# A change to a kernel

A Trainium2 kernel in raw Bass. Each change is traced through the code before it is run; then its result is given, and at the end why.

## The inputs

From the reference program:

~~~python
D_MODEL = 1024
BATCH = 1
SEQ = 512
DEPTH = 2
HEAD_DIM = 64
ATTN_W = D_MODEL // 2
N_Q_HEADS = ATTN_W // HEAD_DIM
N_KV_HEADS = N_Q_HEADS // 4
GQA_GROUP = N_Q_HEADS // N_KV_HEADS
KV_W = N_KV_HEADS * HEAD_DIM
CONV_W = D_MODEL // 4
CONV_HEADS = CONV_W // HEAD_DIM
CONV_K = 3
FFT_W = D_MODEL // 4
FFT_GROUP_DIM = 64
FFT_GROUPS = FFT_W // FFT_GROUP_DIM
MIX_W = ATTN_W + CONV_W + FFT_W
IN_SIZES = (ATTN_W, KV_W, KV_W, ATTN_W, CONV_W, CONV_W, CONV_W, CONV_W, FFT_W, FFT_W)
IN_W = sum(IN_SIZES)
GRID_W = 64
ROPE_THETA = 10000.0
ROPE_HALF = HEAD_DIM // 2
Q_BLOCK = 128
RMS_EPS = 1e-6
LN_EPS = 1e-5
DEEPNORM_ALPHA = (2 * DEPTH) ** 0.25
DEEPNORM_BETA = (8 * DEPTH) ** -0.25
ADA_SCALE = 0.1
N_EVEN = (DEPTH + 1) // 2
N_ODD = DEPTH // 2
D_FF = 2816
FFN_RES = 0.5
NORM_EPS = 1e-6
CHUNK = 64
CONV_W_2 = 4
GLA_HEADS = 4
GLA_DK = 64
GLA_DV = 128
GLA_LORA = 16
GLA_GATE_NORM = 16.0
GLA_QK = GLA_HEADS * GLA_DK
GLA_V = GLA_HEADS * GLA_DV
GDN_HEADS = 4
GDN_DK = 128
def setup_inputs(seed=0):
    out = dict(first_inputs(seed))
    for name, value in second_inputs(seed + 1).items():
        if name != "x":
            out[name + "_2"] = value
    return out
def setup_inputs(seed=0):
    import zlib
    import numpy as np
    out = dict(_drawn_inputs(seed))
    spreads = {}
    factors = {'b_ada': 4.133,
     'q_gain': 8.0,
     'k_gain': 8.0,
     'rwkv_a0_2': 3.509,
     'rwkv_k_k_2': 12.143,
     'rwkv_ln_w_2': 2.96,
     'rwkv_ln_b_2': 6.693,
     'lru_ba_2': 64.0,
     'lru_bx_2': 45.066,
     'lru_conv_b_2': 3.206}
    for name, (base, spread) in spreads.items():
        noise = np.random.default_rng([zlib.crc32(name.encode()), seed]).standard_normal(out[name].shape)
        drawn = base * np.exp(spread * noise) if base else spread * noise
        out[name] = __import__('jax').numpy.asarray(drawn.astype(out[name].dtype))
    for name, factor in factors.items():
        out[name] = (out[name] * factor).astype(out[name].dtype)
    return out
~~~

## The kernel

This version passes the check below. Parts that the changes do not touch are left out, as marked.

~~~python
from contextlib import ExitStack
import numpy as np
import concourse.bass as bass
from concourse import mybir
F32 = mybir.dt.float32
F32R = mybir.dt.float32r
ALU = mybir.AluOpType
ACT = mybir.ActivationFunctionType
AX_X = mybir.AxisListType.X
P = 128
D = 1024
T = 512
KT = D // P
TT = T // P
DEPTH = 2
ALPHA = (2 * DEPTH) ** 0.25
CH = 64
NCH = T // CH
D_FF = 2816
FT = D_FF // P
HALVES = (12, 10)
SLOTS = 4
SPLIT = 4
RING_BANKS = 6
LEAD = 3
UNIT = KT * P
LEVELS = 6
DECAY = float(np.exp(-0.5))
GA0, GC0, GF0, K0, Q0, V0, FU0, N_FIRST = 0, 4, 6, 8, 9, 13, 20, 22
CU, CC, CB = (14, 17), (15, 18), (16, 19)
# ... lines 31 to 37 stand in the diff
             *range(DRAW, DRAW + 4), *range(DZ, DZ + 4), *range(GG, GG + 4)]
EVEN_CONV = {**{U_DK + h: (4 + h, DK + h) for h in range(4)}, **{U_DQ + h: (h, DQ + h) for h in range(4)},
             **{U_DV + h: (8 + h, DV + h) for h in range(4)}}
U_SOLVE, U_STATE = 22, 25
GLR_ROW, DA_ROW, DB_ROW = 0, 32, 64
LX0, R0, RK0, RV0, WA0, GL0, N_ODD = 0, 0, 4, 8, 12, 13, 22
U_WA, U_K, U_V, U_GL, U_R, U_LY = 4, 5, 9, 13, 14, 18
SHIFTED = {U_WA: WA0, U_GL: GL0, **{U_K + j: RK0 + j for j in range(4)}, **{U_R + j: R0 + j for j in range(4)},
           **{U_V + j: RV0 + j for j in range(4)}}
STREAM = []
for _l in range(DEPTH):
    STREAM += [(f"first{_l}", N_FIRST, "k"), (f"firstout{_l}", KT, "k")]
for _i in range(DEPTH):
    for _j in range(2):
        for _q, _half in enumerate(HALVES):
            STREAM += [(f"ffn{_i}{_j}{_q}", 2 * _half, "k"), (f"down{_i}{_j}{_q}", 2 * KT, f"d{_q}")]
        if _j == 0:
            STREAM += [(f"mix{_i}", (N_EVEN, N_ODD)[_i % 2], "k"), (f"mixout{_i}", KT, "k")]
UNIT0, _n = {}, 0
for _name, _count, _kind in STREAM:
    UNIT0[_name] = _n
    _n += _count
N_UNITS = _n
IN_ARRAY, _m = {}, {"k": 0, "d0": 0, "d1": 0}
WIDTH = {"k": UNIT, "d0": HALVES[0] // 2 * P, "d1": HALVES[1] // 2 * P}
UNIT_WIDTH = []
for _name, _count, _kind in STREAM:
    IN_ARRAY[_name] = _m[_kind]
    _m[_kind] += _count
    UNIT_WIDTH += [WIDTH[_kind]] * _count
VECS = [("c", 8), ("bada", 48), ("qg", 2), ("kg", 2), ("cw", 12), ("lng", 16), ("lnb", 16),
        ("nw", 96), ("lorab", 2), ("glan", 1), ("gdnconv", 48), ("alog", 4), ("dtb", 4), ("gdnn", 1),
        ("mu", 14), ("w0", 4), ("a0", 4), ("kk", 4), ("ka", 4), ("rk", 4), ("lnw", 4), ("lnbb", 4),
        ("lconv", 16), ("lconvb", 4), ("lba", 4), ("lbx", 4), ("lam", 4),
        ("eps6", 1), ("eps5", 1), ("epsg", 1), ("one", 1)]
VCOL, _n = {}, 0
for _name, _count in VECS:
# ... lines 75 to 91 left out
def step_counter(name, sem, known, seen):
    count = [0]
    def signal(step=None):
# ... lines 95 to 98 left out
        return sem, 1
    def so_far():
        return sem, count[0]
    def done(*step):
        return sem, known.get((name, step if len(step) > 1 else step[0]), 1)
    return signal, so_far, done
def write_program(nc, known, x_in, w_k, w_d0, w_d1, w_shift, w_ada, c_in, vec_in, cst_in, small_in, dft_in, out):
    with ExitStack() as ctx:
        def sb(name, shape, dt=F32):
            return ctx.enter_context(nc.sbuf_tensor(name, shape, dt))
        def sem(name):
            return ctx.enter_context(nc.semaphore(name))
        X = sb("residual", [P, KT, T])
        with nc.sbuf_tensor("work", [P, 48, T], F32) as BIG:
            pass
        HID = sb("hidden", [P, 24, T], F32R)
        sb("outputs", [P, 8, T])
        H = sb("normed", [P, 2 * KT, T], F32R)
        RING = sb("ring", [P, SLOTS, UNIT])
        WH = sb("weights_high", [P, SPLIT, UNIT], F32R)
        WL = sb("weights_low", [P, SPLIT, UNIT], F32R)
        CST = sb("constants", [P, NC])
        VEC = sb("vectors", [P, NV])
        SMALL = sb("small_weights", [P, NS])
        GATE = sb("silu_gate", [P, 4, T])
        RSTD = sb("rstd", [P, 2, T])
        MOD = sb("modulation", [P, 2, 24])
        SHIFT = sb("bias_offset", [P, 2 + KT])
        STAT = sb("softmax_stats", [P, 4, 32])
        LRUV = sb("lru_vectors", [P, 16])
        STATE = sb("state", [P, 4 * P])
        NORM = sb("norm_columns", [P, 12])
        PS = [ctx.enter_context(nc.psum_tensor(f"bank{i}", [P, T], F32)) for i in range(8)]
        w_loaded = [sem(f"w_loaded{i}") for i in range(SLOTS)]
        unit_high = sem("unit_high")
        unit_split = sem("unit_split")
        unit_used = sem("unit_used")
        vectors_in = sem("vectors_in")
        start_in = sem("start_in")
        x_loaded = [sem(f"x_loaded{i}") for i in range(4)]
        shift_in = [sem(f"shift_in{i}") for i in range(4)]
# ... lines 140 to 146 stand in the diff
        out_stored = sem("out_stored")
        seen = {}
        pe_signal, pe_so_far, pe_done = step_counter("pe", sem("pe_steps"), known, seen)
        act_signal, act_so_far, act_done = step_counter("act", sem("act_steps"), known, seen)
        dve_signal, dve_so_far, dve_done = step_counter("dve", sem("dve_steps"), known, seen)
        def v(name, j=0):
            return VEC[:, VCOL[name] + j:VCOL[name] + j + 1]
        def cst(name, a=0, b=None):
            c, n = CCOL[name]
            return CST[:, c + a:c + (n if b is None else b)]
        def tile(i):
            return BIG[:, i, :]
        def by_tt(ap):
            return ap.rearrange("p (t c) -> p t c", t=TT)
        def by_chunk(ap):
            return ap.rearrange("p (n c) -> p n c", c=CH)
        def mask4(name):
            return cst(name).unsqueeze(1).broadcast_to([P, TT, P])
        def mask_chunks(name):
            return cst(name + "c").unsqueeze(1).broadcast_to([P, 4, CH])
        def compact(norm):
            return norm[0] in ("post", "pln") or norm == ("ln", 1) or norm[0] == "pre" and norm[1].startswith("mix")
        def col(tt, w=P):
            return slice(tt * w, tt * w + w)
        def loaded(u):
            return w_loaded[u % SLOTS], 16 * (u // SLOTS + 1)
        COUNT = {name: count for name, count, _ in STREAM}
        COPIED, n_copied = {}, 0
        for name, count, _ in STREAM:
            if name.startswith(("first", "mix")):
                COPIED[name] = n_copied
                n_copied += count
        def dense_bank(name, j):
            if name.startswith("firstout"):
                return PS[(1, 2, 3, 4, 5, 0)[j % 6]]
            if name == "mixout1":
                return PS[1 + j % 6]
            if name.startswith("first"):
                return PS[2 + j % 4] if j < FILLING else PS[6 + j % 2]
            if name == "mix1":
                return PS[j if j < RING_BANKS else (j - RING_BANKS) % 4]
            if name == "mixout0":
                return PS[(2, 0, 1, 5, 3, 4, 6, 2)[j]]
            if name == "mix0":
                return PS[j if j < RING_BANKS else (j - RING_BANKS) % 3]
            return PS[(COPIED[name] + j) % RING_BANKS]
        def raw(j):
            return (cst("cos"), cst("sin"))[j % 2]
        def cumulated(j):
            return (tile(12), tile(23), tile(22), cst("sel"))[j]
        def gelu_input(i):
            return (raw(U_LY), raw(U_LY + 1), cst("sel"), tile(12))[i]
        def gelu_square(i):
            return (STATE[:], tile(23))[i % 2]
        def lru_square(j):
            return (tile(26), tile(27), tile(13), STATE[:])[j]
        def probs(p, s):
            return GATE[:, s, :] if p % 2 else tile(22 + s)
        FFN_GROUPS = []
        for q, half in enumerate(HALVES):
            FFN_GROUPS += [("pair", q, p, w) for p in range(half) for w in range(2)]
            FFN_GROUPS += [("down", q, t, 0) for t in range(KT)]
        def ffn_group(kind, q, n, w=0):
            return FFN_GROUPS.index((kind, q, n, w))
        def ffn_bank(*group):
            return PS[ffn_group(*group) % RING_BANKS]
# ... lines 213 to 219 stand in the diff
            return VEC[:, VCOL[name]:VCOL[name] + 4]
        Y_FIRST = [Q0, Q0 + 1, Q0 + 2, Q0 + 3, CU[0], CU[1], FU0, FU0 + 1]
        OUT_ORDER = [4, 5, 0, 1, 2, 6, 7, 3]
        TURNED_BY_FT = [CC[0], CB[0]]
        Y_MIX = [[GV, GV + 1, GV + 2, GV + 3, DQ, DQ + 1, DQ + 2, DQ + 3], [44, 45, 46, 47, 0, 1, 2, 3]]
        GSQ = [tile(25), tile(26), tile(27), cst("sel")]
        def gla_state(j, c):
            return tile(28 + 2 * j + (c - 1) // 4)[:, col((c - 1) % 4)]
        GC_ROWS, FADE = [cst("cos"), cst("sin")], [cst("sel"), STATE[:]]
        LOWER, SCORE, STATE_KEPT = [tile(28), tile(29)], [tile(30), tile(31)], tile(27)
        DXS, DXT = [tile(25), tile(26)], [cst("cos"), cst("sin")]
        DNT, DNXS = [tile(9), tile(10)], [cst("sel"), STATE[:]]
        def small(i, n=16):
            return RSTD[:, 0, 32 + 16 * i:32 + 16 * i + n]
        C_A, C_E, C_BETA, C_G, C_GC, C_TOLAST, C_EGC, C_KDEC, C_KLEN, C_D, C_QLEN, C_LAST, C_GSD, C_GRSTD, C_RATE, C_FADE = (
            0, 1, 2, 3, 4, 5, 6, 7, 8, 9, 10, 11, 13, 14, 15, 16)
        C_KSQ, C_MS, C_SD, C_RSTD = 17, 18, 19, 20
        ROW_BANK = [PS[7], PS[5], PS[7], PS[4]]
        def by_tt_head(ap):
            return ap.rearrange("p (t h) -> p t h", t=TT)
        def two_tts(g, ap):
            return ap[:, 8 * g:8 * g + 8].unsqueeze(2).broadcast_to([P, 8, CH])
        def dhead(tt, h):
            return col(4 * (tt % 2) + h, CH)
        LORA_BANKS = ((4, 5), (4, 5), (6, 7), (4, 5))
        KEYED = [tile(i) for i in (32, 33, 34, 35)]
        Z = [tile(40), tile(41), cst("sin"), cst("sel")]
        XS, XT = [tile(12), tile(22)], [tile(23), cst("cos")]
        NT, NXS = [GATE[:, 0, :], GATE[:, 1, :]], [GATE[:, 2, :], GATE[:, 3, :]]
        TOKENS = ((8, 8), (28, 36), (4, 18), (24, 24))
        TOKEN_ORDER = (range(4), (1, 2, 3, 0))
        KEPT, ONE_LESS_KA = MOD[:, 0, :], MOD[:, 1, :]
        def by_head(ap):
            return ap.rearrange("p (h c) -> p h c", c=CH)
        def mask_heads(name):
            return cst(name + "c").unsqueeze(1).broadcast_to([P, 8, CH])
# ... lines 256 to 261 left out
        def _(sp):
# ... lines 263 to 270 left out
                if u >= SLOTS:
                    sp.wait_ge(unit_split, u - SLOTS + 1)
                sp.dma_start(RING[:, u % SLOTS:u % SLOTS + 1, 0:WIDTH[kind]],
                             views[kind][:, at:at + 1, :]).then_inc(w_loaded[u % SLOTS], 16)
            def shift_load(i):
                sp.dma_start(BIG[:, 32 + 4 * i:36 + 4 * i, :], w_shift[:, 4 * i:4 * i + 4, :]).then_inc(shift_in[i], 16)
            def scale_loads(a, b):
                for u in range(a, b):
                    sp.dma_start(scale_chunk(u), w_ada[0][:, 2 * u:2 * u + 2, :]).then_inc(scale_in[u], 16)
            sp.wait_ge(x_loaded[1], 16)
            shift_load(0)
            load(0, "k", 0)
            shift_load(1)
            load(1, "k", 1)
            sp.dma_start(BIG[:, 22:24, :], c_in).then_inc(c_copies_in, 16)
            load(2, "k", 2)
            scale_loads(0, 1)
            shift_load(2)
            scale_loads(1, 3)
            shift_load(3)
            scale_loads(3, KT)
            load(LEAD, "k", LEAD)
            sp.dma_start(CST[:, early:NC], cst_in[:, early:NC]).then_inc(consts_in, 16)
            sp.dma_start(SMALL[:], small_in).then_inc(consts_in, 16)
            for name, count, kind in STREAM:
                for j in range(count):
                    if UNIT0[name] + j >= SLOTS:
                        load(UNIT0[name] + j, kind, IN_ARRAY[name] + j)
            for k in range(KT):
                sp.wait_ge(*dve_done("x", "11", k))
                sp.dma_start(out[:, k, :], X[:, k, :]).then_inc(out_stored, 16)
            sp.wait_ge(out_stored, 16 * KT)
        @block.gpsimd
        def _(pool):
            pool.wait_ge(w_loaded[SLOTS - 1], 16)
            def modulation_loads(a, b):
# ... lines 307 to 324 stand in the diff
            def mm(o, lhsT, rhs, start=True, stop=True):
                return pe.matmul(o, lhsT, rhs, start=start, stop=stop, skip_group_check=True)
            def step(ins, *name):
                ins.then_inc(*pe_signal(name if len(name) > 1 else name[0]))
            def drain(ins):
                ins.then_inc(*pe_signal())
                pe.wait_ge(*pe_so_far())
            def shift_rows(side):
                for k in range(KT):
                    if k % 4 == 0:
                        pe.wait_ge(shift_in[2 * side + k // 4], 16)
                    ins = mm(PS[side][0:1, :], v("c", k), tile(32 + KT * side + k), start=(k == 0), stop=(k == KT - 1))
                step(ins, "modrow", side)
            def shift_columns(side):
                pe.wait_ge(*act_done("modrow", side))
                for u in range(4):
                    ins = mm(PS[7][:, 4 * side + u:4 * side + u + 1], GATE[0:1, 2 + side, col(u)], v("one")[0:1])
                step(ins, "mod", side)
            def product(o, wh, wl, h, low, start, stop):
                mm(o, wh, h, start=start, stop=False)
                mm(o, wh, low, start=False, stop=False)
                return mm(o, wl, h, start=False, stop=stop)
            def unit_product(u, o, hs, ls, at, n, count, midway=None):
                wh, wl = WH[:, u % SPLIT, :], WL[:, u % SPLIT, :]
                for k in range(n):
                    x = at + k
                    if midway and k == 4:
                        midway()
                    ins = product(o, wh[:, col(k)], wl[:, col(k)], hs(x), ls(x), x == 0, x == count - 1)
                ins.then_inc(unit_used, 1)
            def leading_units(u0, banks, name):
                for j in range(LEAD):
                    pe.wait_ge(unit_split, u0 + j + 1)
                for k in range(KT):
                    pe.wait_ge(*act_done("t", name, k))
                    for j in range(LEAD):
# ... lines 361 to 455 left out
            def first_block(l):
                name = f"first{l}"
# ... lines 458 to 496 left out
                def scores(p):
# ... lines 498 to 503 left out
                    if p >= 6 and p % 4 == 2:
                        pe.wait_ge(*dve_done("yattn", l, t - 1))
# ... lines 506 to 518 left out
                def values(t):
# ... lines 520 to 526 left out
                    step(ins, "attn", l, t)
# ... lines 528 to 608 left out
            def ffn(f):
# ... lines 610 to 619 left out
                for q, half in enumerate(HALVES):
                    u0 = UNIT0[f"ffn{f}{q}"]
                    first = 0
                    if q == 0:
                        leading_units(u0, [ffn_bank("pair", 0, j // 2, j % 2)[:] for j in range(LEAD)], f)
                        first = LEAD
                    for j in range(first, 2 * half):
# ... lines 627 to 648 left out
            def even_mixer():
# ... lines 650 to 780 left out
                def key_products():
                    for h in range(4):
                        pe.wait_ge(*act_done("dsilu", h))
                    for tt in range(TT):
# ... lines 785 to 790 left out
                        for c in (2 * tt, 2 * tt + 1):
                            r = CH * (c % 2)
                            for h in range(4):
                                ins = mm(PS[3 + tt][r:r + CH, col(h)].rearrange("p (x c) -> p x c", x=2),
                                         tile(DK + h)[:, col(c, CH)], BIG[:, DK + h:DK + h + 5:4, col(c, CH)])
# ... lines 796 to 1059 left out
            def rwkv():
                def matrices(tt):
                    if tt:
                        pe.wait_ge(*dve_done("rmasked", tt - 1))
                    for bank, left in ((0, 28), (2, 4)):
                        for j in range(4):
                            for c in (2 * tt, 2 * tt + 1):
                                r = CH * (c % 2)
                                for s in range(2):
                                    f = slice(CH * s, CH * s + CH)
                                    ins = mm(PS[bank + s][r:r + CH, col(j)].rearrange("p (x c) -> p x c", x=2),
                                             tile(left + j)[f, col(c, CH)], BIG[f, j:j + 25:24, col(c, CH)])
# ... lines 1072 to 1178 left out
                def group_norm(tt, stage):
                    if stage == 0:
# ... lines 1181 to 1183 left out
                        step(mm(PS[0].rearrange("p (j c) -> p j c", j=4), cst("blk64"), BIG[:, 0:4, col(tt)]), "gmean", tt)
# ... lines 1185 to 1292 left out
        def _(act):
# ... lines 1294 to 1317 left out
                a(tile(k), tile(8 + k), ACT.Square, "sq", ("pln", l), k, chain=False)
            def residual_norm(l):
                norm = ("pln", l)
                shifted_squares(KT - 1, l)
                act.wait_ge(*pe_done("offset", norm))
                a(NORM[:, 0:4], PS[5][:, 0:T:P], ACT.Square, "off", norm, chain=False)
                variance_root(norm)
            def biased(l, k):
                act.wait_ge(*dve_done("xc2", ("ln", l + 1), k))
                a(X[:, k, :], X[:, k, :], ACT.Identity, "x", l, k, bias=v("lnb", 8 * l + k), chain=False)
            def following_norm(l):
                norm = ("ln", l)
                act.wait_ge(*dve_done("lnb"))
                for k in range(KT):
                    act.wait_ge(*dve_done("xn", ("pln", l - 1), k))
                    a(tile(k), X[:, k, :], ACT.Square, "sq", norm, k, bias=SHIFT[:, 2 + k:3 + k], chain=False)
                act.wait_ge(*pe_done("mean", norm))
                a(NORM[:, 8:12], PS[0][:, 0:T:P], ACT.Copy, "mean", norm, chain=False)
                a(NORM[:, 0:4], PS[0][:, 0:T:P], ACT.Square, "off", norm, chain=False)
                variance_root(norm)
            def high(u):
                if u >= N_UNITS:
                    return
                act.wait_ge(*loaded(u))
                if u >= SPLIT:
                    act.wait_ge(unit_used, u - SPLIT + 1)
                w = UNIT_WIDTH[u]
                nc.scalar.activation(WH[:, u % SPLIT, 0:w], RING[:, u % SLOTS, 0:w], ACT.Copy).then_inc(unit_high, 1)
            def split_tiles(name, source, after=None):
                for k in range(KT):
                    act.wait_ge(*(after or dve_done("t", name, k)))
                    a(H[:, k, :], source(k), ACT.Copy, "t", name, k, chain=False)
            def project(name, dest=None, scale=None):
                u0, c0 = UNIT0[name], COPIED[name]
                for j in range(COUNT[name]):
                    if dest is not None:
# ... lines 1354 to 1359 stand in the diff
                    if name.startswith("firstout"):
                        l = int(name[8])
                        if j == 4:
                            act.wait_ge(*pe_done("mean4", ("pln", l)))
                            a(tile(18), PS[6][:], ACT.Copy, "mean4", ("pln", l), scale=2.0, chain=False)
                            shifted_squares(0, l)
                            shifted_squares(1, l)
                        elif j == 5:
                            for k in (2, 3, 4):
                                shifted_squares(k, l)
                        elif j == 6:
                            shifted_squares(5, l)
                            shifted_squares(6, l)
                        elif j == 7:
                            root_table()
            def square_of_output(norm, k, source):
                if k == 0:
                    a(GATE[:, 2, :], source, ACT.Square, "osq", norm, 0, chain=False)
                else:
                    if k >= 3:
                        act.wait_ge(*dve_done("total", norm, k - 2))
                    a(GATE[:, k % 2, :], source, ACT.Square, "osq", norm, k, chain=False)
            def pre_norm(name, w, after):
                for k in range(KT):
                    act.wait_ge(*after(k))
                    a(H[:, k, :], X[:, k, :], ACT.Copy, "t", name, k, scale=v("nw", w * 8 + k), chain=False)
                    a(tile(k), X[:, k, :], ACT.Square, "sq", name, k, chain=False)
            def turned(name, t0, n, bank):
                for t in range(n):
                    act.wait_ge(*pe_done("turn", name, t))
                    a(tile(t0 + t), PS[bank + t][:], ACT.Copy, "turn", name, t, chain=False)
            def first_block(l):
                name = f"first{l}"
                u0, c0 = UNIT0[name], COPIED[name]
                def evict(j, func):
                    act.wait_ge(unit_used, u0 + j + 1)
# ... lines 1396 to 1409 left out
                def turned_probs(p, s):
                    act.wait_ge(*pe_done("turned", l, p, s))
                    if p % 4 == 0 and p:
                        act.wait_ge(*pe_done("attn", l, p // 4 - 1))
                    a(BIG[:, 24 + 4 * s:28 + 4 * s, col(p % 4)], by_tt(PS[4 + s][:]), ACT.Copy, "pT", l, p, s, chain=False)
# ... lines 1415 to 1417 left out
                def high_of_output(k):
                    act.wait_ge(*(dve_done("yattn", l, k) if k < 4 else dve_done("conv", l, k - 4) if k < 6 else
# ... lines 1420 to 1481 left out
            def even_mixer():
# ... lines 1483 to 1552 left out
                def solved(c):
                    tt, r = c // 2, slice(CH * (c % 2), CH * (c % 2) + CH)
                    act.wait_ge(*pe_done("dx", c))
                    a(BIG[r, DV:DV + 4, col(tt)], by_tt(PS[4][r, :]), ACT.Copy, "dv", c, chain=False)
                def output(tt):
# ... lines 1558 to 1561 left out
                    a(BIG[:, DQ:DQ + 4, col(tt)], by_tt(PS[6][:]), ACT.Copy, "dsq", tt, chain=False)
# ... lines 1563 to 1744 left out
            def rwkv():
                for tt in range(TT):
# ... lines 1747 to 1753 left out
                    for q in TOKEN_ORDER[tt > 0]:
                        base = TOKENS[q][1]
                        act.wait_ge(*pe_done("rtok", tt, q))
                        a(BIG[:, base:base + 4, col(tt)], by_tt(PS[4 + q][:]), ACT.Copy, "rtok", tt, q, chain=False)
                act.wait_ge(*pe_done("rz", 3))
                a(Z[3], PS[4][:], ACT.Copy, "rz", 3, chain=False)
                def output(tt):
                    act.wait_ge(*pe_done("ryc", 2 * tt + 1))
                    a(BIG[:, 0:4, col(tt)], by_tt(PS[7][:]), ACT.Copy, "ry", tt, chain=False)
                for half in range(2):
# ... lines 1764 to 1769 left out
                    for tt in (2 * half, 2 * half + 1):
                        act.wait_ge(*pe_done("rw", tt))
                        for odd in range(2):
                            a(BIG[:, 24:28, tt * P + CH * odd:tt * P + CH * odd + CH],
# ... lines 1774 to 1779 left out
                def square(tt):
                    act.wait_ge(*dve_done("gcentred", tt))
                    a(by_tt(tile(22)), BIG[:, 0:4, col(tt)], ACT.Square, "gsq", tt, chain=False)
# ... lines 1783 to 1785 left out
                def high_of_output(tt):
                    act.wait_ge(*dve_done("rfinal", tt))
                    if tt < 3:
                        a(H[:, 4:8, col(tt)], BIG[:, 0:4, col(tt)], ACT.Copy, "ty", tt, chain=False)
# ... lines 1790 to 1813 left out
            for l in range(DEPTH):
# ... lines 1815 to 1827 left out
                for k in range(KT):
                    act.wait_ge(*dve_done("t", f"first{l}", k))
                    a(H[:, k, :], tile(8 + k), ACT.Identity, "t", f"first{l}", k, bias=MOD[:, l, k:k + 1], chain=False)
# ... lines 1831 to 1835 left out
            for i in range(DEPTH):
                pre_norm(f"{i}0", 6 * i, lambda k: dve_done("x", "01", k) if i else dve_done("x", "first", 1, k))
# ... lines 1838 to 1854 left out
        def _(dve):
# ... lines 1856 to 1890 left out
            def normed_input(l, after):
                for k in range(KT + 1):
                    if k < KT:
                        d(stt(tile(8 + k), tile(8 + k), MOD[:, l, 8 + k:9 + k], PS[7][:] if l else RSTD[:, 1, :], ALU.mult, ALU.mult),
                          "t", f"first{l}", k, chain=False)
                    if k:
                        dve.wait_ge(*act_done("t", f"first{l}", k - 1))
                        d(stt(H[:, KT + k - 1, :], tile(7 + k), MOD[:, l, k - 1:k], H[:, k - 1, :].bitcast(F32),
                              ALU.add, ALU.subtract), "h", f"first{l}", k - 1, chain=False)
                    if k < KT - 1:
                        after(k + 1)
            def first_norm():
# ... lines 1903 to 1914 left out
                for u in range(KT):
                    ada(1, u)
# ... lines 1917 to 1966 left out
            def last_norm(l):
                for k in range(KT + 2):
# ... lines 1969 to 1972 left out
                    if 0 < k <= KT:
                        dve.wait_ge(*dve_done("xn", ("pln", l), k - 1))
                        d(ve.tensor_scalar(X[:, k - 1, :], X[:, k - 1, :], v("lnb", 8 * l + k - 1), None, ALU.add),
                          "x", "first", l, k - 1, chain=False)
# ... lines 1977 to 1979 left out
            def low_of_normed(name, w, k):
                dve.wait_ge(*act_done("t", name, k))
                d(stt(H[:, KT + k, :], X[:, k, :], v("nw", w * 8 + k), H[:, k, :].bitcast(F32), ALU.mult, ALU.subtract),
                  "h", name, k, chain=False)
            def sum_of_squares(name):
                for n in (4, 2, 1):
                    for k in range(n):
                        dve.wait_ge(*act_done("sq", name, k + n))
                        if n < 4:
                            dve.wait_ge(*dve_done("sums", name, 2 * n + k + n))
                        d(ve.tensor_tensor(tile(k), tile(k), tile(k + n), ALU.add),
                          *(("sum", name) if n == 1 else ("sums", name, n + k)), chain=False)
            def pre_norm(name, w, lows_first):
                sum_of_squares(name)
                for j in range(LEAD):
                    low(lows_first + j + SPLIT)
                reciprocal_std(("pre", name))
                low(lows_first + LEAD + SPLIT)
                if compact(("pre", name)):
                    dve.wait_ge(*act_done("rstd", ("pre", name)))
            def total_of_output(norm, k):
                if 0 < k < KT - 1:
                    dve.wait_ge(*act_done("osq", norm, k))
                    if k > 1:
                        dve.wait_ge(*dve_done("total", norm, k - 1))
                    d(ve.tensor_tensor(GATE[:, 2, :], GATE[:, 2, :], GATE[:, k % 2, :], ALU.add), "total", norm, k,
                      chain=False)
            def post_norm(name, w, factor, last_low, following=None, w2=None):
                reciprocal_std(("post", name))
                low(last_low)
                dve.wait_ge(*pe_done("spread", ("post", name)))
                for k in range(KT + 1):
                    if k < KT:
                        d(stt(tile(24 + k), tile(24 + k), v("nw", w * 8 + k), PS[7][:], ALU.mult, ALU.mult))
                        d(stt(X[:, k, :], tile(24 + k), factor, X[:, k, :], ALU.mult, ALU.add), "x", name, k, chain=False)
                    if k and following:
# ... lines 2016 to 2022 stand in the diff
                  chain=(u == KT - 1))
                if u == KT - 1:
                    m = MOD[:, l, 8 * part:8 * part + 8]
                    d(stt(m, m, 1.0 if part else 0.0, VEC[:, VCOL["bada"] + 8 * q:VCOL["bada"] + 8 * q + 8], ALU.add, ALU.add),
                      chain=(q == 1))
            def shift():
                dve.wait_ge(*pe_done("mod", 1))
                d(ve.tensor_tensor(MOD[:, 0, 0:8], PS[7][:, 0:8], VEC[:, VCOL["bada"]:VCOL["bada"] + 8], ALU.add), "shift0",
                  chain=False)
            def first_block(l):
                name = f"first{l}"
                u0, c0 = UNIT0[name], COPIED[name]
                def normed(i):
                    dve.wait_ge(*act_done("rsd", l, i))
                    r, x = tile(17 + i), tile(ROPED[i])
                    d(ve.reciprocal(r, r))
                    d(stt(x, x, v("qg" if i else "kg", l), r, ALU.mult, ALU.mult), "rn", l, i)
                def roped(i):
                    dve.wait_ge(*pe_done("rot", l, i))
                    r, x = tile(17 + i), tile(ROPED[i])
                    d(ve.tensor_tensor(r, PS[7][:], cst("sin"), ALU.mult), "rotated", l, i, chain=False)
                    d(ve.tensor_tensor(x, x, cst("cos"), ALU.mult))
                    d(ve.tensor_tensor(x, x, r, ALU.add), "rope", l, i)
                for j in range(FILLING):
                    low(u0 + j + SPLIT)
# ... lines 2048 to 2058 stand in the diff
                        normed(j - K0)
                    if 2 <= j - K0 < 7:
                        roped(j - K0 - 2)
                def largest(p, s):
                    w = 2 * p + s
                    d(ve.reduce_max(STAT[:, 0, w:w + 1], PS[2 * (p % 2) + s][:], AX_X))
                    d(ve.tensor_scalar(STAT[:, 1, w:w + 1], STAT[:, 0, w:w + 1], -0.125, None, ALU.mult),
                      "negmax", l, p, s, chain=False)
                def scaled_probs(p, s):
                    w = 2 * p + s
                    dve.wait_ge(*act_done("exp", l, p, s))
                    d(ve.reciprocal(STAT[:, 3, w:w + 1], STAT[:, 2, w:w + 1]))
                    d(ve.tensor_scalar(probs(p, s), probs(p, s), STAT[:, 3, w:w + 1], None, ALU.mult), "probs", l, p, s)
                def gated(t):
                    dve.wait_ge(*pe_done("attn", l, t))
                    d(ve.tensor_tensor(tile(Q0 + t), PS[0][:], tile(GA0 + t), ALU.mult), "yattn", l, t, chain=False)
                def conv(j, part):
                    u, y, w = GATE[:, 3, :], tile(CU[j]), 6 * l + j
                    if part == 0:
                        dve.wait_ge(tile_copied, c0 + CB[j] + 1)
                        d(ve.tensor_tensor(u, tile(CC[j]), tile(CU[j]), ALU.mult))
                        d(ve.tensor_scalar(y, u, v("cw", w + 2), None, ALU.mult))
                    elif part == 1:
                        d(stt(y[:, 1:T], u[:, 0:T - 1], v("cw", w), y[:, 1:T], ALU.mult, ALU.add))
                        d(stt(y[:, 0:T - 1], u[:, 1:T], v("cw", w + 4), y[:, 0:T - 1], ALU.mult, ALU.add))
                    else:
                        d(ve.tensor_tensor(y, y, tile(CB[j]), ALU.mult))
                        d(ve.tensor_tensor(y, y, tile(GC0 + j), ALU.mult), "conv", l, j)
                def folded(j):
                    x, back = tile(FU0 + j)[:, 1:T // 2], tile(FU0 + j)[:, T - 1:T // 2:-1]
                    dve.wait_ge(tile_copied, c0 + FU0 + j + 1)
                    if j == 0:
                        d(ve.memset(GATE[:, 3, 0:T:T // 2], 0.0), chain=False)
                    d(ve.tensor_tensor(difference(j, 1), x, back, ALU.subtract))
                    d(ve.tensor_tensor(x, x, back, ALU.add), "folded", l, j, chain=False)
                for p in range(PAIRS + 1):
                    for s in range(2):
                        if p:
                            scaled_probs(p - 1, s)
                    if p < PAIRS:
                        dve.wait_ge(*pe_done("score", l, p))
                        largest(p, 0)
                        largest(p, 1)
                    if p % 4 == 1 and p > 1:
                        gated(p // 4 - 1)
                    if p == 12:
                        folded(1)
                    if p % 2 == 0 and 2 <= p <= 12:
                        low(u0 + FILLING + p // 2 - 1 + SPLIT)
                    if 3 <= p <= 5:
                        conv(0, p - 3)
                    if 9 <= p <= 11:
                        conv(1, p - 9)
                    if p == 11:
                        folded(0)
                name = f"firstout{l}"
                def low_of_output(k):
                    dve.wait_ge(*act_done("t", name, k))
                    d(ve.tensor_tensor(H[:, KT + k, :], tile(Y_FIRST[k]), H[:, k, :].bitcast(F32), ALU.subtract),
                      "h", name, k, chain=False)
                for k in OUT_ORDER[:2]:
                    low_of_output(k)
                for j in range(2):
                    dve.wait_ge(*pe_done("four", l, j))
                    d(ve.tensor_tensor(tile(Y_FIRST[6 + j]), PS[6 + j][:], tile(GF0 + j), ALU.mult), "four", l, j,
                      chain=False)
# ... lines 2125 to 2130 stand in the diff
                    d(ve.tensor_tensor(tile(8 + k), X[:, k, :], tile(18), ALU.subtract), "xs", norm, k, chain=False)
                def square_sum(k):
                    dve.wait_ge(*act_done("sq", norm, k))
                    d(ve.tensor_tensor(tile(0), tile(0), tile(k), ALU.add), *(("qsum", norm) if k == 5 else ()))
                for k in range(KT):
                    dve.wait_ge(tile_copied, COPIED[f"firstout{l}"] + k + 1)
                    if l and k == 0:
                        dve.wait_ge(*act_done("x", l - 1, KT - 1))
                    d(stt(X[:, k, :], X[:, k, :], ALPHA, tile(24 + k), ALU.mult, ALU.add), "res", l, k)
                    if k == 1:
                        d(ve.tensor_tensor(tile(16), X[:, 0, :], X[:, 1, :], ALU.add))
                    elif 2 <= k <= 3:
                        d(ve.tensor_tensor(tile(16), tile(16), X[:, k, :], ALU.add), *(("rsum4", norm) if k == 3 else ()))
                    elif k == 4:
                        d(ve.tensor_tensor(tile(17), tile(16), X[:, k, :], ALU.add))
                    elif k > 4:
                        d(ve.tensor_tensor(tile(17), tile(17), X[:, k, :], ALU.add), *(("rsum", norm) if k == 7 else ()))
                    if k == 5:
                        d(stt(tile(17), tile(18), -8.0, tile(17), ALU.mult, ALU.add))
                        for i in (2, 3, 4):
                            shifted(i)
                        square_sum(1)
                        square_sum(2)
                    elif k == 6:
                        shifted(5)
                        shifted(6)
                        for i in (3, 4, 5):
                            square_sum(i)
                    if k < 6:
                        low(UNIT0[f"firstout{l}"] + k + SPLIT)
                    if k == 4:
                        dve.wait_ge(*act_done("mean4", norm))
                        shifted(0)
                        shifted(1)
                residual_norm(l)
            def project_scaled(name):
# ... lines 2167 to 2207 left out
            def even_mixer():
# ... lines 2209 to 2325 left out
                def from_values(c):
                    tt, r = c // 2, slice(CH * (c % 2), CH * (c % 2) + CH)
                    dve.wait_ge(*pe_done("dks", c))
                    x = BIG[r, DV:DV + 4, col(tt)]
# ... lines 2330 to 2344 left out
                def delta_gated(tt):
                    dve.wait_ge(*act_done("dsq", tt))
                    dve.wait_ge(*act_done("silu", U_DZ + 3))
                    o = BIG[:, DQ:DQ + 4, col(tt)]
                    d(stt(o, o, v("gdnn"), BIG[:, DZ:DZ + 4, col(tt)], ALU.mult, ALU.mult), "dgated", tt, chain=False)
# ... lines 2350 to 2358 left out
                def delta_scaled(tt):
                    dve.wait_ge(*pe_done("drows", tt))
                    dve.wait_ge(*dve_done("dgated", tt))
                    o = BIG[:, DQ:DQ + 4, col(tt)]
# ... lines 2363 to 2598 left out
            def rwkv():
                dve.wait_ge(unit_used, UNIT0["mix1"] + N_ODD)
                for tt in range(TT):
# ... lines 2602 to 2617 left out
                    for s in range(2):
                        at = slice(tt * P + CH * s, tt * P + CH * s + CH)
                        masked(BIG[:, 28:32, at], s, 0, "incl")
                        masked(BIG[:, 4:8, at], 2 + s, 0, "incl", *(("rmasked", tt) if s else ()))
# ... lines 2622 to 2700 left out
                def group_norm(tt, stage):
                    y = BIG[:, 0:4, col(tt)]
# ... lines 2703 to 2870 left out
def _constants():
# ... lines 2872 to 2885 left out
    first = p % 32 < 16
    perm[p[first] + 16, p[first]] = -1.0
    perm[p[~first] - 16, p[~first]] = 1.0
# ... lines 2889 to 2928 left out
def kernel(**inputs):
# ... lines 2930 to 2935 left out
    w_shift = a["w_ada"][0, :, 0:D].reshape(KT, P, 2, T).transpose(1, 2, 0, 3).reshape(P, 16, T)
    w_ada = np.stack([a["w_ada"][l, :, q * D:q * D + D].T.reshape(KT, P, 2, T).transpose(1, 0, 2, 3).reshape(P, 16, T)
                      for l in range(DEPTH) for q in range(3) if l or q])
    c_in = np.broadcast_to(a["c"].reshape(1, 2, T), (P, 2, T))
    constants, dft = _constants()
    x = a["x"][0].T.reshape(KT, P, T).transpose(1, 0, 2)
    arrays = {"x_in": x, "w_k": w_k, "w_d0": w_d0, "w_d1": w_d1, "w_shift": w_shift, "w_ada": w_ada, "c_in": c_in, "vec_in": _vectors(a), "cst_in": constants,
# ... lines 2943 to 2956 left out
~~~

## The check

Each version is built for the chip and then run in the instruction-level simulator with its race detector on. The run must end, and the outputs must be finite and agree with the reference within bounds. A version can fail by a data race, a semaphore race, a deadlock, NaN or inf, wrong values, a read of memory that it has not written, or a refusal by the build. The simulator fills memory that was never written with NaN and refuses most reads of bytes that still belong to an earlier tile.

## Change 1, to the kernel above

~~~diff
--- before.py
+++ after.py
@@ -31,7 +31,7 @@
 ROPED = (K0, Q0, Q0 + 1, Q0 + 2, Q0 + 3)
 FILLING = 16
 PAIRS = 16
-GATE1 = 3 * KT
+SCALE1, GATE1 = 2 * KT, 3 * KT
 U_SM, U_GK, U_GQ, U_GV, U_DK, U_DQ, U_DV, U_DZ, U_GG, N_EVEN = 0, 1, 3, 5, 9, 13, 17, 21, 25, 29
 SM, GK, GQ, GV, DRAW, DK, DQ, DV, DZ, GG = 0, 1, 3, 5, 9, 13, 17, 1, 21, 9
 EVEN_TILE = [SM, GK, GK + 1, GQ, GQ + 1, *range(GV, GV + 4), *range(DRAW, DRAW + 4), *range(DZ, DZ + 4),
@@ -140,7 +140,7 @@
         c_copies_in = sem("c_copies_in")
         c_again_in = sem("c_again_in")
         scale_in = [sem(f"scale_in{u}") for u in range(KT)]
-        ada_in = [sem(f"ada_in{i}") for i in range(4)]
+        ada_in = [sem(f"ada_in{i}") for i in range(8)]
         tile_copied = sem("tile_copied")
         consts_in = sem("consts_in")
         dft_in_s = sem("dft_in")
@@ -213,7 +213,10 @@
         def scale_chunk(u):
             return GATE[:, 0:2, :] if u == 7 else BIG[:, (24, 26, 28, 30, 16, 18, 20)[u]:(26, 28, 30, 32, 18, 20, 22)[u], :]
         def ada_chunk(m):
-            return BIG[:, 24 + 2 * (m % 4):26 + 2 * (m % 4), :]
+            first = 0 if SCALE1 + 4 <= m < GATE1 else 24
+            return BIG[:, first + 2 * (m % 4):first + 2 + 2 * (m % 4), :]
+        def ada_signal(m):
+            return ada_in[m % 4 + (4 if SCALE1 + 4 <= m < GATE1 else 0)]
         def difference(j, a=0, b=2 * P):
             return GATE[:, 3, 2 * P * j + a:2 * P * j + b]
         def v4(name):
@@ -307,18 +310,22 @@
                 for m in range(a, b):
                     if m < 4:
                         pool.wait_ge(*dve_done("ada", 0, m))
+                    elif m == SCALE1:
+                        pool.wait_ge(*pe_done("attn", 0, 3))
+                        pool.dma_start(BIG[:, 22:24, :], c_in).then_inc(c_again_in, 16)
+                    elif m == SCALE1 + 4:
+                        pool.wait_ge(*dve_done("yattn", 0, 3))
                     elif m == GATE1:
                         pool.wait_ge(*dve_done("res", 0, KT - 1))
-                        pool.dma_start(BIG[:, 22:24, :], c_in).then_inc(c_again_in, 16)
                     elif m < GATE1 or m >= GATE1 + 4:
                         pool.wait_ge(*dve_done("ada", 1 + (m - 4) // KT, (m - 4) % KT))
-                    pool.dma_start(ada_chunk(m), w_ada[1 + m // KT][:, 2 * (m % KT):2 * (m % KT) + 2, :]).then_inc(ada_in[m % 4], 16)
+                    pool.dma_start(ada_chunk(m), w_ada[1 + m // KT][:, 2 * (m % KT):2 * (m % KT) + 2, :]).then_inc(ada_signal(m), 16)
             def dft_load(l):
                 pool.wait_ge(tile_copied, COPIED[f"first{l}"] + N_FIRST)
                 pool.dma_start(BIG[:, 32:36, :], dft_in).then_inc(dft_in_s, 16)
-            modulation_loads(0, GATE1)
+            modulation_loads(0, SCALE1)
             dft_load(0)
-            modulation_loads(GATE1, 4 * KT)
+            modulation_loads(SCALE1, 4 * KT)
             dft_load(1)
         @block.tensor
         def _(pe):
@@ -1354,6 +1361,8 @@
                         act.wait_ge(unit_used, u0 + j + 1)
                         if name.startswith("mixout"):
                             square_of_output("mix" + name[6], j, dense_bank(name, j)[:])
+                        elif name == "firstout0":
+                            act.wait_ge(*dve_done("ada", 3, KT - 1 if j == 4 else j // 2))
                         nc.scalar.activation(tile(dest + j), dense_bank(name, j)[:], ACT.Copy,
                                              scale=1.0 if scale is None else scale(j)).then_inc(tile_copied, 1)
                     high(u0 + j + SPLIT)
@@ -2016,7 +2025,11 @@
                         low_of_normed(following, w2, k - 1)
             def ada(q, u):
                 l, part = divmod(q, 3)
-                dve.wait_ge(*((ada_in[((q - 2) * KT + u) % 4], 16 * (((q - 2) * KT + u) // 4 + 1)) if q > 1 else (scale_in[u], 16)))
+                m = (q - 2) * KT + u
+                if q == 1:
+                    dve.wait_ge(scale_in[u], 16)
+                else:
+                    dve.wait_ge(ada_signal(m), 16 * (1 if SCALE1 + 4 <= m < GATE1 else m // 4 + (m < GATE1)))
                 w = scale_chunk(u) if q == 1 else ada_chunk((q - 2) * KT + u)
                 d(ve.scalar_tensor_tensor(out=w, in0=w, scalar=v("one"), in1=BIG[:, 22:24, :], op0=ALU.mult, op1=ALU.mult,
                                           accum_out=MOD[:, l, 8 * part + u:8 * part + u + 1]), "ada", q - 1, u,
@@ -2048,11 +2061,9 @@
                     if l == 0:
                         if j == K0 + 1:
                             dve.wait_ge(consts_in, 32)
-                        for m in range(3 * j, 3 * j + 3) if j < KT else ():
+                        for m in range(2 * j, 2 * j + 2) if j < KT else ():
                             ada(2 + m // KT, m % KT)
                     elif j < KT:
-                        if j == 0:
-                            dve.wait_ge(c_again_in, 16)
                         ada(2 + GATE1 // KT, j)
                     if K0 <= j < V0:
                         dve.wait_ge(tile_copied, c0 + j + 1)
@@ -2125,6 +2136,10 @@
                 gated(3)
                 for k in OUT_ORDER[2:]:
                     low_of_output(k)
+                if l == 0:
+                    dve.wait_ge(c_again_in, 16)
+                    for u in range(KT):
+                        ada(4, u)
             def residual(l):
                 norm = ("pln", l)
                 def shifted(k):
~~~

### Trace

**Step 1. Hunks in order.**
- `SCALE1, GATE1 = 2 * KT, 3 * KT`: 16 and 24.
- `ada_in` grows from 4 to 8 semaphores.
- `ada_chunk(m)`: m = 20..23 move to tiles 0..7; the others stay in tiles 24..31. `ada_signal(m)`: m = 20..23 use `ada_in[4..7]`.
- Pool: m = 16 waits `attn 0,3` and reloads `c_in` into tiles 22..23; m = 20 waits `yattn 0,3`; m = 24 keeps its `res` wait and loses the reload. `dft_load(0)` moves from after m = 23 to after m = 15.
- ACT `project`: a new wait on `ada 3` for `firstout0`.
- DVE `ada`: new wait values.
- DVE first block: two chunks per trip instead of three; the `c_again_in` wait for l = 1 is removed.
- DVE after `gated(3)`, l = 0: a `c_again_in` wait, then `ada(4, 0..7)`.

**Step 2. Chunk numbers and consumers.** `m = (q - 2) * KT + u`. In the first block, j = 0 runs m = 0, 1; j = 4 runs m = 8, 9 (q = 3); j = 7 runs m = 14, 15. `ada(4, u)` then covers 16..23, and `ada(2 + GATE1 // KT, j)` is `ada(5, j)`, covering 24..31. Every chunk is consumed once, in load order. The step name is `"ada", q - 1, u`, so q = 4 signals `ada 3`, the name ACT waits for.

**Step 3. Do semaphore values agree with increments?** `ada_in[0]` receives m = 0, 4, 8, 12, 16, 24, 28, hence totals 16, 32, 48, 64, 80, 96, 112. The wait is `m // 4 + (m < GATE1)`: m = 0 gives 1, m = 12 gives 4, m = 16 gives 5, m = 24 gives 6, m = 28 gives 7. All match. Chunks 20..23 each have a fresh semaphore and wait 16. For q = 1, m is negative, but that branch uses `scale_in[u]`.

Could two loads share a semaphore in flight? The Trainium skill's DMA page warns of exactly that. The load of m = 16 follows `attn 0,3`, which depends on probabilities that DVE scaled after waiting for m = 12. The load of m = 20 could overlap m = 16, but uses `ada_in[4]`. The load of m = 24 follows `res 0,7`, which DVE signals after `ada(4, 7)`. No two uncompleted loads share one.

**Step 4. Is the reload of tiles 22..23 safe?** Even pairs use `tile(22 + s)` as `probs`; the last is p = 14, since p = 15 uses GATE. PE must turn those probabilities, ACT copies them to `pT`, and PE's `values(3)` reads `pT` before `attn 0,3`. The earlier `ada` reads of `c_in` precede those probabilities on DVE. So earlier users have finished. The reload completes into `c_again_in`, and DVE waits 16 before `ada(4, 0)`.

The l = 1 wait is gone, but its reader `ada(5, j)` is also on DVE, after that wait. Does anything overwrite tiles 22..23 between? Printed residual code uses tiles 0..18 and 24..31; in block 1 the first probabilities come after the j loop. The earlier version loaded `c_in` at `res 0,7`, so the norm that follows already had to leave it alone. The Fourier copies on ACT are left out and cannot be inspected; `TURNED_BY_FT` names tiles 15 and 16.

**Step 5. Tiles 24..31 for m = 16..19.** m = 16 waits on `attn 0,3`, the last read of `pT`. The queue issues m = 17..19 afterwards, with trivially met waits on `ada 2,5`, `2,6` and `2,7`: (17 - 4) // 8 = 1, remainder 5. The previous reader is closed.

The next writer is ACT's `project("firstout0", 24)`, writing `tile(24 + j)`. Its wait is `KT - 1 if j == 4 else j // 2`. j = 0, 1 wait for `ada 3,0`, which owns tiles 24..25; j = 2, 3 wait for `ada 3,1`; j = 4 waits for `ada 3,7`; j = 5 and j = 6, 7 ask for 2 and 3, already covered. Each in-place product has ended before the overwrite. At m = 24, `res 0,7` follows all reads of `tile(24 + k)`; m = 25..27 queue behind it.

**Step 6. Are tiles 0..7 free for m = 20..23?** They hold GA (0..3), GC (4..5) and GF (6..7). Last readers on DVE: `conv` part 2 at p = 5 and p = 11 for GC; `four` for GF; `gated(3)` for tile 3. Is `four` before `gated(3)`? Yes: the `four` loop is at lines 2121 to 2124 and the hunk begins with `gated(3)`. The DVE step count at `yattn 0,3` therefore covers all of them, and DVE is a strict FIFO.

m = 20 takes tiles 0..1; m = 23 takes 6..7. m = 21 additionally waits `ada 3,1`, since (21 - 4) = 17 gives 1 + 2 and remainder 1. The next writer is ACT at j == 4: `shifted_squares(0, l)` writes `tile(0)`. The `ada 3,7` wait at j = 4 precedes it on the same queue. That is why j = 4 is singled out; it closes all eight tiles. DVE's `square_sum` on tile 0 comes later still, and the outputs in `Y_FIRST` (9..12, 14, 17, 20, 21) do not overlap.

**Step 7. Could the new waits make a cycle?** DVE at `ada(4, 0)` needs Pool's m = 16, which needs `attn 0,3`; `gated(3)` already needed that. `ada(4, 4)` needs `yattn 0,3`, signalled earlier by DVE. `ada(4, 5)` needs m = 21, which needs `ada 3,1`, also earlier. The lows before it need ACT's `t firstout0`, which must precede the dense output work. ACT's new wait at j = 0 needs only DVE's `ada 3,0`. PE's unit 4 of `firstout0` needs `low`, issued in `residual` at k = 0 after `tile_copied`, and ACT reaches j = 0 once the products are done. The lows for units 0..3 were issued at p = 6..12 (p = 12 gives u0 + 25). No cycle.

Pool's order: m = 15 waits `ada 2,3`, then `dft_load(0)` waits for 22 copies, then m = 16 waits for `attn`. The DFT load is now ahead of the attention wait, so Fourier work cannot be blocked by it. m = 28 waits `ada 4,0`, met in block 1.

**Step 8. Does the earlier DFT load overwrite something?** Tiles 32..35 held `w_shift`. Waiting for 22 tile copies places it after the first products. Removing m = 16..23 from in front drops only `ada` waits, which concern other tiles.

**Step 9. MOD readers.** `normed_input(1)` reads `MOD[:, 1, 8 + k]`. The accumulations and their bias add are on DVE before `residual(0)`, whose default chained steps lie between. The shift columns (q = 3) are finished in the first loop, as are the block 0 gate columns (q = 2, j = 0..3) before `firstout0`. The product's operands and shapes are unchanged, [P, 2, T] each; no space is added.

**Step 10. Weighing.** No fault was found in the printed lines. The riskiest access is the DMA of chunks 20..23 into tiles 0..7, closed before by `dve_done("yattn", 0, 3)` and after by ACT's `ada 3,7` wait at j = 4. The residual doubt is the unprinted Fourier copies between `attn 0,3` and the dense output. The forecast is a pass.

Verdict before the run: it passes the check (chance of passing: 87 in 100).

### Result

The version passed the check. It also gave the right result on a Trainium2 chip.

## Why change 1 passed

A near version failed with a semaphore race:

~~~text
SemaphoreRace: DVE (I-19381) waits for semaphore $127 ada_in0 >= 80, which can be met by Pool (I-988) (incremented it to 80) and also by Pool (I-996) (incremented it to 96): on hardware the wait may pass after either.
~~~

From that version to this one:

~~~diff
--- before.py
+++ after.py
@@ -141,5 +141,5 @@
         c_again_in = sem("c_again_in")
         scale_in = [sem(f"scale_in{u}") for u in range(KT)]
-        ada_in = [sem(f"ada_in{i}") for i in range(4)]
+        ada_in = [sem(f"ada_in{i}") for i in range(8)]
         tile_copied = sem("tile_copied")
         consts_in = sem("consts_in")
@@ -216,4 +216,6 @@
             first = 0 if SCALE1 + 4 <= m < GATE1 else 24
             return BIG[:, first + 2 * (m % 4):first + 2 + 2 * (m % 4), :]
+        def ada_signal(m):
+            return ada_in[m % 4 + (4 if SCALE1 + 4 <= m < GATE1 else 0)]
         def difference(j, a=0, b=2 * P):
             return GATE[:, 3, 2 * P * j + a:2 * P * j + b]
@@ -318,5 +320,5 @@
                     elif m < GATE1 or m >= GATE1 + 4:
                         pool.wait_ge(*dve_done("ada", 1 + (m - 4) // KT, (m - 4) % KT))
-                    pool.dma_start(ada_chunk(m), w_ada[1 + m // KT][:, 2 * (m % KT):2 * (m % KT) + 2, :]).then_inc(ada_in[m % 4], 16)
+                    pool.dma_start(ada_chunk(m), w_ada[1 + m // KT][:, 2 * (m % KT):2 * (m % KT) + 2, :]).then_inc(ada_signal(m), 16)
             def dft_load(l):
                 pool.wait_ge(tile_copied, COPIED[f"first{l}"] + N_FIRST)
@@ -2024,5 +2026,9 @@
             def ada(q, u):
                 l, part = divmod(q, 3)
-                dve.wait_ge(*((ada_in[((q - 2) * KT + u) % 4], 16 * (((q - 2) * KT + u) // 4 + 1)) if q > 1 else (scale_in[u], 16)))
+                m = (q - 2) * KT + u
+                if q == 1:
+                    dve.wait_ge(scale_in[u], 16)
+                else:
+                    dve.wait_ge(ada_signal(m), 16 * (1 if SCALE1 + 4 <= m < GATE1 else m // 4 + (m < GATE1)))
                 w = scale_chunk(u) if q == 1 else ada_chunk((q - 2) * KT + u)
                 d(ve.scalar_tensor_tensor(out=w, in0=w, scalar=v("one"), in1=BIG[:, 22:24, :], op0=ALU.mult, op1=ALU.mult,
~~~

The easiest place to break is the overlap of the loads of chunks 16 and 20. Pool starts m = 16 after `attn 0,3` and m = 20 after `yattn 0,3`. Neither waits for `ada 3,0`, the consumer of chunk 16, because m = 20 lands in tiles 0..1 while m = 16 lands in tiles 24..25. Both loads can therefore be in flight together.

In the near version both increment `ada_in[m % 4]`, that is `ada_in[0]`, to 80 and then 96. The message names exactly that: the DVE wait for 80 can be met by Pool (I-988) or by Pool (I-996). By count, I-988 is m = 16 and I-996 is m = 20.

Here `ada_signal(m)` gives m = 20..23 `ada_in[4..7]`, each used once, so `ada_in[0]` next rises at m = 24, after `res 0,7`, which DVE signals after `ada(4, 7)`. The wait counts follow: `m // 4 + (m < GATE1)` is 5 for m = 16, 6 for m = 24 and 7 for m = 28.

The deciding rule, one semaphore per in-flight load where a wait counts only the earlier load, is in the Trainium skill's DMA page, and the message agrees. In the original kernel chunk 20 reused chunk 16's tiles, so its load waited for chunk 16's `ada` first.

The trace in hindsight. The forecast was right.

Step 3 decided it: it asked whether "two loads share a semaphore in flight", found that m = 20 "could overlap m = 16", and closed it with `ada_in[4]`. Recounted, `ada_in[0]` ends at 16 × 7 = 112, and the waits for m = 0, 12, 16, 24 and 28 come to 1, 4, 5, 6 and 7 times 16, as it stated.

Step 4 left the Fourier copies on ACT open, as left-out lines, and step 10 carried that doubt. The check's pass settles it for the simulator; the chip run showed a right result only.

To carry over. When a change moves DMA loads to a second buffer so that they no longer wait for the earlier chunk's reader, check whether two loads on one semaphore can now be in flight together while a wait counts only the earlier one, and recount the waits for each semaphore.
